# A change to a kernel

A Trainium2 kernel in raw Bass. Each change is traced through the code before it is run; then its result is given, and at the end why.

## The inputs

From the reference program:

~~~python
D_MODEL = 2048
BATCH = 1
SEQ = 256
DEPTH = 2
PLE_DIM = 256
POOL_EXPAND = 2
E_POOL = POOL_EXPAND * D_MODEL
POOL_WINDOWS = (2, 4, 8, 16)
N_POOL_GROUPS = len(POOL_WINDOWS)
G_POOL = E_POOL // N_POOL_GROUPS
N_HEADS = D_MODEL // 128
Q_RANK = 512
KV_RANK = 512
NOPE_DIM = 128
ROPE_DIM = 64
V_DIM = 128
QK_DIM = NOPE_DIM + ROPE_DIM
E_MLA = N_HEADS * V_DIM
ROPE_THETA = 10000.0
Q_BLOCK = 128
SM_SCALE = QK_DIM ** -0.5
NEG_INF = -1e30
EPS = 1e-6
N_POOL_LAYERS = (DEPTH + 1) // 2
N_MLA_LAYERS = DEPTH // 2
MLA_IN_DIM = Q_RANK + KV_RANK + ROPE_DIM + E_MLA
DEPTH_2 = 1
MEM_LEN = 256
HEAD_DIM = 64
A_WIDTH = 3 * D_MODEL // 8
A_HEADS = A_WIDTH // HEAD_DIM
A_PATTERNS = ((128, 1), (512, 4), (2048, 16))
B_WIDTH = D_MODEL // 4
B_HEADS = B_WIDTH // HEAD_DIM
BLOCK_Q = 128
C_HEADS = 4
C_VW = 3 * D_MODEL // 8
C_DV = C_VW // C_HEADS
C_DK = C_DV // 2
C_KW = C_HEADS * C_DK
C_GATE_RANK = 16
C_GATE_TAU = 16.0
C_CHUNK = 64
MIX_WIDTH = A_WIDTH + B_WIDTH + C_VW
def setup_inputs(seed=0):
    out = dict(first_inputs(seed))
    for name, value in second_inputs(seed + 1).items():
        if name != "x":
            out[name + "_2"] = value
    return out
def setup_inputs(seed=0):
    import zlib
    import numpy as np
    out = dict(_drawn_inputs(seed))
    spreads = {}
    factors = {'pool_scale': 2.949,
     'mla_q_norm': 4.87,
     'mla_kv_norm': 3.716,
     'ple_norm': 8.0,
     'mem_norm_2': 8.0,
     'f_bias_2': 64.0,
     'c_gate_b_2': 7.554,
     'c_norm_2': 5.779,
     'norm_cross_2': 8.0,
     'conv_b_2': 38.233,
     'norm_ffn_2': 8.0}
    for name, (base, spread) in spreads.items():
        noise = np.random.default_rng([zlib.crc32(name.encode()), seed]).standard_normal(out[name].shape)
        drawn = base * np.exp(spread * noise) if base else spread * noise
        out[name] = __import__('jax').numpy.asarray(drawn.astype(out[name].dtype))
    for name, factor in factors.items():
        out[name] = (out[name] * factor).astype(out[name].dtype)
    return out
~~~

## The kernel

This version passes the check below. Parts that the changes do not touch are left out, as marked.

~~~python
# ... lines 1 to 4 stand in the diff
from concourse import mybir
F32, F32R, I32 = mybir.dt.float32, mybir.dt.float32r, mybir.dt.int32
ACT = mybir.ActivationFunctionType
ALU = mybir.AluOpType
AXX = mybir.AxisListType.X
D = 2048
T = 256
KT = D // 128
# ... lines 13 to 16 left out
HEADS = 16
Q_RANK = KV_RANK = 512
NOPE, ROPE, VD = 128, 64, 128
A_W, B_W, C_KW, C_VW = 768, 512, 384, 768
A_H, B_H, C_H, C_DK, C_DV = 12, 8, 4, 96, 192
Z_W = 3 * A_W + 3 * B_W + B_H + 2 * C_KW + 2 * C_VW + 16
Z_QA, Z_KA, Z_VA = 0, A_W, 2 * A_W
Z_QB, Z_KB, Z_VB = 3 * A_W, 3 * A_W + B_W, 3 * A_W + 2 * B_W
# ... lines 25 to 33 left out
MASKED = -1e30
MIN_W = (Q_RANK + KV_RANK + ROPE + D) // 7
# ... lines 36 to 40 left out
LINEARS = [("pool", 160, 24), ("pool_out", 64, 4), ("proj0", 4, 4), ("gate0", 32, 4), ("mla_in", 56, 7), ("uq", 12, 6),
# ... lines 42 to 44 left out
CHUNKS_END = {n: sum(c for _, _, c in LINEARS[:k + 1]) for k, (n, _, _) in enumerate(LINEARS)}
# ... lines 46 to 52 left out
GAIN = {name: 128 * t + sum(n for _, n in tile[:k]) for t, tile in enumerate(GAIN_TILES) for k, (name, _) in enumerate(tile)}
def shape_constants():
    s, t = np.arange(128)[:, None], np.arange(256)[None, :]
    ident = np.eye(128, dtype=np.float32)
# ... lines 57 to 64 left out
    causal = np.where(s + 128 - t >= 0, 0.0, MASKED).astype(np.float32)
# ... lines 66 to 88 left out
    trio = np.concatenate([(a <= b), np.ones((128, 128), bool)], 1).astype(np.float32)
    freq = (10000.0 ** (-np.arange(0, ROPE, 2, dtype=np.float32) / np.float32(ROPE))).astype(np.float32)
# ... lines 91 to 96 stand in the diff
    def at(self, name, k=0):
        v = self.n.get(name, 0) + k
        return self.reg * self.per[name] + v if self.reg is not None and self.per.get(name) else v
    def add(self, name, k=1):
        self.n[name] = self.n.get(name, 0) + k
    @contextmanager
    def loop(self, reg, turns, **per):
        begin = dict(self.n)
        self.reg, self.per = reg, per
        yield
        got = {k: v - begin.get(k, 0) for k, v in self.n.items() if v != begin.get(k, 0)}
        assert got == {k: v for k, v in per.items() if v}, f"loop counts {got}, said {per}"
        for k, v in got.items():
            self.n[k] = begin.get(k, 0) + turns * v
        self.reg, self.per = None, {}
# ... lines 112 to 116 left out
def build(nc, a, out):
# ... lines 118 to 120 left out
    def S(name):
        if name not in sems:
            sems[name] = ctx.enter_context(nc.semaphore(name))
        return sems[name]
    base = (nc.sbuf_base + 63) // 64 * 64
    limit = nc.sbuf_usable_end
    def at(name, off, shape, dt=F32):
        size = int(np.prod(shape[1:])) * 4
        assert base + off + size <= limit, (name, base + off + size - limit)
        return nc.alloc_sbuf_tensor_at(name, shape, dt, offset=base + off)[:]
# ... lines 131 to 139 left out
    ident = fixed("identity", [128, 128])
    gain = fixed("gain_columns", [128, 512])
    causal = fixed("causal_mask", [128, 256])
    junk = fixed("junk", [128, 512])
    sums = fixed("square_sums", [128, 16, 2, 4])
# ... lines 145 to 150 left out
    def arena(name, off, shape, dt=F32):
        return at(name, A0 + off, shape, dt)
# ... lines 153 to 173 left out
    kpt = arena("k_pe_T", 41472, [64, T])
    gm = arena("mla_gate", 42496, [128, 2, D])
    qt = arena("mla_q", 58880, [128, 2, HEADS * 192])
    kv = arena("mla_kv", 83456, [128, 2, HEADS * 256])
# ... lines 178 to 186 left out
    posf = arena("positions_f", 112672, [128, 2])
    freqs = arena("rope_freq", 112704, [128, 32])
# ... lines 189 to 196 stand in the diff
    LG_ = [arena(f"logits{j}", 7680 * j + 5632, [128, 512]) for j in range(4)]
    assert 7680 * 4 <= 32768
    nmx = arena("neg_max", 30720, [128, 4, 2])
    psm = arena("prob_sum", 30752, [128, 4, 2])
    prc = arena("prob_scale", 30784, [128, 4, 2])
    KVM = 115456 - 512
    memt = arena("mem_tokens", 32768, [128, 2, D])
    kvm = arena("mem_kv", KVM, [128, 2, 1024])
    relb = arena("rel_bias", 32768, [128, A_H, T])
    Z0 = 32768 + A_H * T * 4
# ... lines 207 to 212 stand in the diff
    glt = arena("gl_T", MIX0 + 6272, [17, T])
    w2a = arena("gate_w2", MIX0 + 7296, [17, C_KW])
    trio = arena("running_sum", MIX0 + 8832, [128, 256])
    relone = arena("rel_onehot", MIX0 + 9856, [33, 384])
    relrow = arena("rel_rows", MIX0 + 11392, [A_H, 384])
    flip = arena("flip", MIX0 + 12928, [128, 128])
    reltab = arena("rel_table", MIX0 + 13440, [33, A_H])
    fbias = arena("f_bias", MIX0 + 13504, [128, B_H])
    lf8 = arena("log_forget", MIX0 + 13536, [128, 2, B_H])
    crow, ncrow = junk[0:B_H, 0:256], junk[0:B_H, 256:512]
    ck2 = arena("forget_k", 32768, [2, B_H, T])
    cq2 = arena("forget_q", 40960, [2, B_H, T])
    dmat = arena("gla_sums", Z0 + 4096, [128, 9, 128])
    gmask = arena("gla_masks", Z0 + 4 * Z_W, [128, 8, 128])
    cnb = arena("c_norm", Z0 + 4 * Z_W + 4096, [128, C_DV])
    assert 4096 + 9 * 512 <= 3 * A_W * 4 and 4096 + C_DV * 4 <= 3 * A_W * 4
    gq = arena("gla_q_T", 0, [96, C_H, T])
    gk = arena("gla_k_T", 4096, [96, C_H, T])
# ... lines 231 to 236 left out
    cqt = arena("cross_q", 32768, [128, 2, 512])
    cot = arena("cross_out", 36864, [128, 2, 512])
# ... lines 239 to 246 left out
    ps = ctx.enter_context(nc.psum_tensor("ps", [128, 8, 512], F32))[:]
    def MM(s, tt):
        return ps[:, 2 * s + tt, :]
    def TB(b):
        return ps[:, 4 + b, :]
# ... lines 252 to 268 left out
    def products(eng, linear, more=0):
        eng.wait_ge(S("w_used"), UNITS_END[linear] + RING + more)
    def evacuated(eng, linear):
        for back in (2, 1):
            c = CHUNKS_END[linear] - back
            eng.wait_ge(S(f"mm_free{c % 2}"), c // 2 + 2)
# ... lines 275 to 282 stand in the diff
            eng.wait_ge(S(f"t_free{b}"), (t.n["bank"] - b + 3) // 4 + 1)
    def gated(eng, n, chunks=4):
        eng.wait_ge(S("gated"), 2 + 4 * n + chunks)
    AT = {"mla": 0, "a": 16, "b": 28, "cross": 36, "end": 40}
    def heads_done(eng, before):
        eng.wait_ge(S("at_done"), AT[before] + 4)
# ... lines 289 to 293 left out
    def load_gains(eng, tiles, sem):
        for n in tiles:
            at_row = 0
# ... lines 297 to 313 stand in the diff
    @block.sync
    def _(sp):
        t = Tally()
        def unit(src, kts, width):
            slot = t.n.get("unit", 0) % RAW
            sp.wait_ge(S("w_lo"), t.at("unit", 1))
            if t.reg is not None:
                sp.sem_inc(S("units_begun"), 1)
            n = len(kts) * width
            dst = raw[:, slot, 0:n].rearrange("p (k n) -> p k n", n=width)
            sp.dma_start(dst, src).then_inc(S(f"raw_full{slot}"), 16)
            t.add("unit")
        def chunk(w, nkt, col, width=512):
            for kts in units_of(nkt, width):
                unit(w[:, kts[0]:kts[-1] + 1, bass.ds(col, width)], kts, width)
        def load(dst, src, sem):
            sp.dma_start(dst, src).then_inc(S(sem), 16)
        for tt in range(2):
            load(h[:, tt, :], a["x"][0, tt * 128:(tt + 1) * 128, :], "h_in")
        load(band.rearrange("p w n -> p (w n)"), a["c_band"], "band_in")
        with sp.Fori(0, WB) as g, t.loop(g, WB, unit=UNITS_POOL):
# ... lines 335 to 341 left out
        with sp.Fori(0, 2) as g, t.loop(g, 2, unit=32):
            for c in range(2):
                chunk(w_pout, 32, g * 1024 + c * 512)
        def columns(w, col=0):
# ... lines 346 to 357 left out
        with sp.Fori(0, 2) as g, t.loop(g, 2, unit=8):
# ... lines 359 to 364 left out
        for col, width in Z_FIRST:
            chunk(w_in2, KT, col, width)
        with sp.Fori(0, 2) as g, t.loop(g, 2, unit=16):
            for c in range(2):
                chunk(w_in2, KT, g * 2 * ZW + (c + 4) * ZW, ZW)
        for col, width in Z_LAST:
            chunk(w_in2, KT, col, width)
        chunk(w_out2, KT, 0)
        sp.wait_ge(S("at_L"), AT["b"])
        sp.wait_ge(S("at_stage"), AT["b"])
        load(ck2[0:1, :, :].rearrange("o h t -> o (h t)"), ncrow, "forget_in")
        load(ck2[1:2, :, :].rearrange("o h t -> o (h t)"), a["c_ones"], "forget_in")
        load(cq2[0:1, :, :].rearrange("o h t -> o (h t)"), a["c_ones"], "forget_in")
        load(cq2[1:2, :, :].rearrange("o h t -> o (h t)"), crow, "forget_in")
        for c in range(1, NCH):
            chunk(w_out2, KT, c * 512)
        chunk(w_cq, KT, 0)
        for c in range(NCH):
            chunk(w_co, 4, c * 512)
        with sp.Fori(0, 10) as g, t.loop(g, 10, unit=16):
# ... lines 385 to 391 left out
        for c in range(2):
            sp.wait_ge(S("final"), c + 1)
            load(out[0, c * 128:(c + 1) * 128, :], fout[:, c, :], "out_done")
        sp.wait_ge(S("out_done"), 32)
    @block.tensor
    def _(pe):
        t = Tally()
        pe.sem_inc(S("w_used"), RING)
# ... lines 400 to 405 left out
        def to_bank(src, f0, tiles=2):
# ... lines 407 to 412 left out
        def xpose(src, nkt, ready=None):
# ... lines 414 to 424 left out
        def chunk(xhi, xlo, nkt, width=512, ready=None):
# ... lines 426 to 428 left out
            for kts in units:
                slot = t.n.get("unit", 0) % RING
                pe.wait_ge(S("w_lo"), t.at("unit", RAW + 1))
                for n, k in enumerate(kts):
# ... lines 433 to 436 left out
                    for tt in range(2):
                        tok = slice(tt * 128, tt * 128 + 128)
                        dst = MM(s, tt)[:, 0:width]
# ... lines 440 to 447 left out
        def first_chunk(src, source_ready=None, width=512):
            first = t.n["bank"]
# ... lines 450 to 462 left out
        def linear(src, source_ready=None):
# ... lines 464 to 485 left out
        with pe.Fori(0, WB) as g, t.loop(g, WB, unit=UNITS_POOL, chunk=6, set0=3, set1=3, bank=8, bank0=2, bank1=2,
                                         bank2=2, bank3=2):
            for c in range(3):
                chunk(xh, xl, KT, ready=ready if c == 0 else None)
                if c == 1:
                    before = [(f"mm_free{s}", t.at(f"set{s}", 1)) for s in range(2)]
# ... lines 492 to 505 left out
            before = []
# ... lines 507 to 509 left out
            for c in range(2):
                pe.wait_ge(S(before[c][0]), before[c][1])
# ... lines 512 to 517 left out
        def layer_end(n, ready_ple):
            for c in range(NCH):
                chunk(ph, pl, 2, ready=ready_ple if c == 0 else None)
            linear(h, lambda g: pe.wait_ge(S(f"h_post{n}"), g // 2 + 1))
# ... lines 522 to 527 left out
        for tt in range(2):
# ... lines 529 to 535 left out
            chunk(qlh, qll, 4, ready=ready_q if c == 0 else None)
# ... lines 537 to 590 stand in the diff
        linear(gm)
# ... lines 592 to 598 left out
        pe.matmul(TB(b)[0:A_H, 0:384], reltab, relone, start=True, stop=True).then_inc(S("t_full"), 1)
        first_chunk(h, lambda g: gated(pe, 1, g // 2 + 1), Z_FIRST[0][1])
        chunk(xh, xl, KT, Z_FIRST[1][1])
        for n in range(A_H // 2):
            if n == 0:
                pe.wait_ge(S("rel_in"), 16 * A_H)
            b = take_bank()
            pe.matmul(TB(b), flip, relb[:, 2 * n:2 * n + 2, :].rearrange("p h n -> p (h n)"), start=True, stop=True).then_inc(S("t_full"), 1)
# ... lines 607 to 609 left out
        for tt in range(2):
# ... lines 611 to 614 left out
        for tt in range(2):
            b = take_bank()
            pe.matmul(TB(b)[:, 0:C_KW], glt[:, tt * 128:tt * 128 + 128], w2a, start=True, stop=True).then_inc(S("t_full"), 1)
# ... lines 618 to 620 left out
        pe.matmul(TB(b)[0:B_H, 0:256], lf8[:, 0, :], trio, start=True, stop=False)
        pe.matmul(TB(b)[0:B_H, 128:256], lf8[:, 1, :], trio[:, 0:128], start=False, stop=True).then_inc(S("t_full"), 1)
        chunk(xh, xl, KT, ZW)
# ... lines 624 to 633 stand in the diff
                for tt in range(2):
                    last = pe.transpose(TB(b)[0:C_DK, m * 256 + tt * 128:m * 256 + tt * 128 + 128],
# ... lines 636 to 649 left out
        for tt in range(2):
            b = take_bank()
            tok = slice(tt * 128, tt * 128 + 128)
# ... lines 653 to 668 left out
        for hd in range(C_H):
# ... lines 670 to 672 left out
            last = pe.matmul(ps[:, hd, C_DV:2 * C_DV], gat[:, 1, hd, :], v1, start=False, stop=True)
        last.then_inc(S("gla_o"), 1)
# ... lines 675 to 682 stand in the diff
            chunk(xh, xl, 4, ready=ready if c == 0 else None)
        first_chunk(h, lambda g: chunk_out(pe, "co", g // 2))
# ... lines 685 to 697 left out
        with pe.Fori(0, 9) as g, t.loop(g, 9, unit=16, chunk=2, set0=1, set1=1, bank=4, bank0=1, bank1=1, bank2=1, bank3=1):
# ... lines 699 to 708 left out
    def _(act):
        t = Tally()
        def hi(k):
            for _ in range(k):
                u = t.n.get("unit", 0)
                if t.reg is not None or u < TOTAL_UNITS:
                    slot = u % RAW
                    full = 16 * (u // RAW + 1)
                    act.wait_ge(S(f"raw_full{slot}"), t.reg * (t.per["unit"] * 16 // RAW) + full if t.reg is not None else full)
                    act.wait_ge(S("w_used"), t.at("unit", 1))
                    act.activation(w_hi[:, u % RING, :], raw[:, slot, :], ACT.Copy).then_inc(S("w_hi"), 1)
# ... lines 720 to 726 left out
        def skip(units):
            hi(units)
            t.add("chunk")
        def xpose_hi(dst, nkt, g0=None):
            for g in range(nkt // 2):
# ... lines 732 to 735 left out
                else:
                    for k in range(2):
                        last = act.activation(dst[:, 2 * g + k, :], bank[:, k * 256:k * 256 + 256], ACT.Copy,
                                              scale=gain[:, g0 + 2 * g + k:g0 + 2 * g + k + 1])
                last.then_inc(S("x_hi"), 1)
                t.add("bank")
        def square(src, dst, scale=1.0, width=512):
            if t.n.get("junk"):
                act.wait_ge(S("junk_written"), t.at("junk"))
            act.activation(junk[:, 0:width], src, ACT.Square, scale=scale, accum_out=dst).then_inc(S("junk_written"), 1)
            t.add("junk")
        def squares(src, slot):
# ... lines 748 to 751 left out
            act.sem_inc(S(f"sums{slot}"), 1)
        def first_chunk(g0=None, src=None, slot=None):
# ... lines 754 to 759 left out
            if src is not None:
                act.wait_ge(S("junk_written"), t.at("junk"))
                act.sem_inc(S(f"sums{slot}"), 1)
# ... lines 763 to 772 left out
        def read_out(s, dst, func=ACT.Copy, scale=None, width=512):
# ... lines 774 to 798 left out
        with act.Fori(0, WB) as g, t.loop(g, WB, unit=UNITS_POOL, chunk=6, bank=8):
# ... lines 800 to 807 left out
            for c in range(2):
                for k2 in range(2):
                    b = t.n["bank"] % 4
                    act.wait_ge(S("t_full"), t.at("bank", 1))
                    for k in range(2):
                        f = c * 4 + 2 * k2 + k
                        last = act.activation(y32[:, bass.ds(g * 8 + f, 1), :].rearrange("p o n -> p (o n)"),
                                              TB(b)[:, k * 256:k * 256 + 256], ACT.Copy,
                                              scale=gain[:, bass.ds(g * 8 + (GAIN["pool_scale"] + f), 1)])
# ... lines 817 to 820 left out
        for n in range(4):
            act.activation(yh[:, 8 * n:8 * n + 8, :], y32[:, 8 * n:8 * n + 8, :], ACT.Copy).then_inc(S("y_hi"), 1)
# ... lines 823 to 842 left out
        for tt in range(2):
# ... lines 844 to 847 left out
        for tt in range(2):
# ... lines 849 to 853 left out
        for tt in range(2):
# ... lines 855 to 858 left out
        for c in range(4):
            col = c * MIN_W + MIN_W - more - ROPE
# ... lines 861 to 865 left out
        act.activation(kpt, TB(b)[0:64, 0:256], ACT.Copy).then_inc(S(f"t_free{b}"), 1)
# ... lines 867 to 871 left out
        for c in range(6):
            read_out(chunk(2), lambda tt: qt[:, tt, c * 512:(c + 1) * 512], scale=4)
# ... lines 874 to 901 stand in the diff
            mixer_chunk(chunk(8) if c else first_chunk(), 6, c)
# ... lines 903 to 920 left out
        for hd in range(A_H):
# ... lines 922 to 933 left out
        act.activation(la, la, ACT.Exp, scale=-1.0).then_inc(S("gate_exp"), 1)
# ... lines 935 to 939 left out
        with act.Fori(0, 2) as g, t.loop(g, 2, unit=16, chunk=2):
            for c in range(2):
# ... lines 942 to 949 stand in the diff
            b = t.n["bank"] % 4
            act.activation(gq[:, hd, :], TB(b)[0:C_DK, 0:256], ACT.Copy, scale=C_DK ** -0.5)
            act.activation(gk[:, hd, :], TB(b)[0:C_DK, 256:512], ACT.Copy).then_inc(S(f"t_free{b}"), 1)
# ... lines 953 to 960 left out
        for tt in range(2):
# ... lines 962 to 965 left out
        for tt in range(2):
# ... lines 967 to 969 left out
        act.sem_inc(S("gla_squares"), 1)
# ... lines 971 to 973 left out
        for c in range(1, NCH):
# ... lines 975 to 981 stand in the diff
            skip(2)
        products(act, "co")
# ... lines 984 to 994 left out
        with act.Fori(0, 9) as g, t.loop(g, 9, unit=16, chunk=2, conv=1, bank=4):
            up_turn(512, 512)
        up_turn(512, 384)
        for n in range(4):
            act.wait_ge(S("y_pairs"), 2 * n + 2)
            act.activation(fyh[:, 8 * n:8 * n + 8, :], fy[:, 8 * n:8 * n + 8, :], ACT.Copy).then_inc(S("fy_hi"), 1)
# ... lines 1001 to 1004 left out
        for n in range(4, 6):
            k = slice(8 * n, min(8 * n + 8, FKT))
            act.activation(fyh[:, k, :], fy[:, k, :], ACT.Copy).then_inc(S("fy_hi"), 1)
# ... lines 1008 to 1013 left out
    def _(dve):
        t = Tally()
        dve.sem_inc(S("w_lo"), RAW)
        for name in ("mm_free0", "mm_free1", "t_free0", "t_free1", "t_free2", "t_free3"):
            dve.sem_inc(S(name), 1)
        dve.sem_inc(S("gated"), 2)
        dve.sem_inc(S("at_done"), 4)
        dve.sem_inc(S("at_PTE"), 4)
        def link(ins):
            ins.then_inc(S("dve_chain"), 1)
            t.add("chain")
            dve.wait_ge(S("dve_chain"), t.at("chain"))
# ... lines 1026 to 1039 left out
        def skip(units):
            lo(units)
            t.add("chunk")
        def xpose_lo(dst, hi_part, nkt, g0=None):
# ... lines 1044 to 1070 left out
        def mean(slot, width, cols=NCH):
# ... lines 1072 to 1077 left out
        def norm(slot, width=D):
# ... lines 1079 to 1085 left out
        for tt in range(2):
# ... lines 1087 to 1103 left out
        with dve.Fori(0, WB) as g, t.loop(g, WB, unit=UNITS_POOL, chunk=6, bank=8, xh=4):
# ... lines 1105 to 1108 left out
            for c in range(2):
                s = chunk(4)
                if c == 0:
                    for k in range(2):
                        dve.wait_ge(S(f"mm_free{k}"), t.reg * 3 + (t.n["chunk"] - 1) // 2 + 1)
# ... lines 1114 to 1179 left out
        last = rope(kpe[:, :, 0:32], kpe[:, :, 32:64], rc_cos, rc_sin, [x[:, :, 0, :] for x in (ra, rb, rc_, rd)])
        last.then_inc(S("k_roped"), 1)
        t.add("bank")
        xpose_lo(qll, qlh, 4, GAIN["q_norm"])
# ... lines 1184 to 1231 stand in the diff
            skip(8)
        layer_end(1, 6, "mla_out")
# ... lines 1234 to 1244 left out
        for tt in range(2):
            dve.wait_ge(S("t_full"), t.at("bank", 1))
            b = t.n["bank"] % 4
            dve.tensor_copy(la[:, tt, 0:C_KW], TB(b)[:, 0:C_KW]).then_inc(S(f"t_free{b}"), 1)
# ... lines 1249 to 1255 left out
        dve.tensor_scalar(lf8, lgd[:, :, C_KW:C_KW + B_H], 8.0, None, ALU.mult).then_inc(S("log_forget"), 1)
# ... lines 1257 to 1260 left out
        for _ in Z_LAST:
            skip(8)
# ... lines 1263 to 1270 stand in the diff
            dve.wait_ge(S("t_full"), t.at("bank", 1))
            b = t.n["bank"] % 4
            src = TB(b).rearrange("p (h n) -> p h n", h=C_H)
            if first:
                ins = dve.tensor_tensor(gat[:, tt], src, gmask[:, 0, :].unsqueeze(1).broadcast_to([128, C_H, 128]), ALU.mult)
# ... lines 1276 to 1281 left out
        for tt in range(2):
            attn_part(tt, 0, True)
        banks_read(dve, t)
        def decayed(lv):
            dve.wait_ge(S("gla_e"), lv + 1)
            dve.tensor_tensor(gqs[lv % 2], gq, ge[lv % 2], ALU.mult)
            dve.tensor_tensor(gks[lv % 2], gk, ge[lv % 2], ALU.mult).then_inc(S("gla_s"), 1)
# ... lines 1289 to 1296 left out
        for tt in range(2):
            last = dve.tensor_copy(oc[:, tt], ps[:, 0:4, tt * C_DV:(tt + 1) * C_DV])
        link(last)
        dve.sem_inc(S("gla_out_read"), 1)
        dve.wait_ge(S("gla_squares"), 1)
        dve.tensor_scalar(cst[:, 0, :], cst[:, 0, :], 1.0 / C_DV, EPS, ALU.mult, ALU.add).then_inc(S("gla_ms"), 1)
        dve.wait_ge(S("gla_root"), 1)
        link(dve.reciprocal(cst[:, 2, :], cst[:, 1, :]))
        def gla_norm(g):
# ... lines 1306 to 1308 left out
            if g == 1:
                dve.wait_ge(S("rc_gate"), 1)
                mc = mix[:, :, A_W + B_W:D]
                dve.tensor_tensor(mc, mc, oc.rearrange("p t h n -> p t (h n)"), ALU.mult).then_inc(S("mix_ready"), 1)
# ... lines 1313 to 1319 left out
        add_chunk(s, 0)
# ... lines 1321 to 1327 stand in the diff
        first_chunk(GAIN["ffn"], 11)
        def up_turn(width, tile, then, units=8):
# ... lines 1330 to 1337 left out
            col = lambda name, k: gain[:, bass.ds(tile + (GAIN[name] + k), 1)]
# ... lines 1339 to 1352 left out
            dve.sem_inc(S(f"t_free{(b0 + 1) % 4}"), 1)
            dve.sem_inc(S("conv_done"), 1)
# ... lines 1355 to 1360 left out
            for k2 in range(2):
                n = min(2, nt - 2 * k2)
                b = t.n["bank"] % 4
                ins = dve.tensor_tensor(fy[:, bass.ds(tile + 2 * k2, n), :], fcv[:, 2 * k2:2 * k2 + n, :],
# ... lines 1365 to 1368 left out
            dve.sem_inc(S(f"t_free{b}"), 1)
            t.add("pair")
        with dve.Fori(0, 9) as g, t.loop(g, 9, unit=16, chunk=2, chain=3, bank=4, conv=1, pair=1):
# ... lines 1372 to 1387 left out
        for tt in range(2):
            dve.scalar_tensor_tensor(fout[:, tt, :], h[:, tt, :], rstd[:, 12, tt:tt + 1], fgain, ALU.mult, ALU.mult)\
               .then_inc(S("final"), 1)
# ... lines 1391 to 1411 stand in the diff
            products(pool, "pool" if n == 0 else "ukv", 8)
            load(pgain, a["post_norm"][n:n + 1, :].broadcast_to([128, D]), f"post_gain_in{n}")
        load(posi, a["positions"].rearrange("o (t p) -> p (o t)", p=128), "pos_in")
        load(freqs, a["c_freq"].broadcast_to([128, 32]), "pos_in")
        load_gains(pool, (1, 2, 3), "rows_in1")
# ... lines 1417 to 1425 stand in the diff
        pool.memset(reltab, 1.0).then_inc(S("ones_set"), 1)
        pool.memset(glt, 1.0).then_inc(S("ones_set"), 1)
# ... lines 1428 to 1430 left out
        load(reltab[0:BUCKETS, :], a["rel_table_2"], "rel_tables")
        load(w2a[0:16, :], a["c_gate_w2_2"][0], "hyb_in")
# ... lines 1433 to 1456 stand in the diff
_INS = ["x", "p", "positions", "pre_norm", "post_norm", "pool_w_in", "pool_w_group", "pool_scale", "pool_w_out", "mla_w_in",
        "mla_q_norm", "mla_w_uq", "mla_kv_norm", "mla_w_ukv", "mla_w_out", "ple_norm", "ple_w_gate", "ple_w_proj", "mem_2",
# ... lines 1459 to 1474 left out
~~~

## The check

Each version is built for the chip and then run in the instruction-level simulator with its race detector on. The run must end, and the outputs must be finite and agree with the reference within bounds. A version can fail by a data race, a semaphore race, a deadlock, NaN or inf, wrong values, a read of memory that it has not written, or a refusal by the build. The simulator fills memory that was never written with NaN and refuses most reads of bytes that still belong to an earlier tile.

## Change 1, to the kernel above

~~~diff
--- before.py
+++ after.py
@@ -1,4 +1,5 @@
 import math
+from collections import namedtuple
 from contextlib import ExitStack, contextmanager
 import numpy as np
 import concourse.bass as bass
@@ -91,6 +92,7 @@
     return {"ident": ident, "flip": np.ascontiguousarray(ident[::-1]), "band": band.reshape(128, 4 * 384), "causal": causal, "rel": rel, "decay": decay,
             "masks": masks, "trio": trio, "freq": freq[None, :],
             "ones": np.ones((1, B_H * T), np.float32)}
+Attention = namedtuple("Attention", "name heads d dv keys0")
 class Tally:
     def __init__(self):
         self.n, self.reg, self.per = {}, None, {}
@@ -189,8 +191,11 @@
     ang = arena("angle", 112896, [128, 2, 32])
     turns_ = arena("angle_turns", 113152, [128, 2, 32])
     red = arena("angle_reduced", 113408, [128, 2, 32])
-    SQ = [arena(f"q_staged{j}", 7680 * j, [128, 2, 192]) for j in range(4)]
-    SK = [arena(f"k_staged{j}", 7680 * j + 1536, [128, 2, 128]) for j in range(4)]
+    MLA_STAGE = [32768, 35328, 37888, 118784]
+    SQ = {"mla": [arena(f"q_staged{j}", MLA_STAGE[j], [128, 2, 192]) for j in range(4)],
+          "cross": [arena(f"cross_q_staged{j}", 7680 * j, [128, 2, 128]) for j in range(4)]}
+    SK = {"mla": [arena(f"k_staged{j}", MLA_STAGE[j] + 1536, [128, 2, 128]) for j in range(4)],
+          "cross": [arena(f"cross_k_staged{j}", 7680 * j + 1024, [128, 2, 128]) for j in range(4)]}
     QK = [arena(f"qk_T{j}", 7680 * j + 2560, [128, 2, T]) for j in range(4)]
     PTS = [arena(f"p_T{j}", 7680 * j + 2560, [128, 4, 128]) for j in range(4)]
     QP = [arena(f"q_pe_T{j}", 7680 * j + 4608, [64, T]) for j in range(4)]
@@ -207,6 +212,9 @@
     z = arena("z", Z0, [128, 2, Z_W])
     MIX0 = Z0 + 2 * Z_W * 4
     mix = arena("mixed", MIX0, [128, 2, D])
+    hyb_stage = [MIX0 + 4 * (A_W + B_W) + 1024 * j for j in range(3)] + [MIX0 + 4 * D + 4 * (A_W + B_W)]
+    SQ["a"] = SQ["b"] = [arena(f"hybrid_q_staged{j}", hyb_stage[j], [128, 2, 64]) for j in range(4)]
+    SK["a"] = SK["b"] = [arena(f"hybrid_k_staged{j}", hyb_stage[j] + 512, [128, 2, 64]) for j in range(4)]
     lgd = arena("log_decay", 110784, [128, 2, 392])
     la = arena("gate_abs", MIX0, [128, 2, 392])
     lm = arena("gate_min", MIX0 + 3136, [128, 2, 392])
@@ -275,8 +283,8 @@
     def gate_columns_out(eng):
         for n in (CHUNKS_END["ckv"], CHUNKS_END["ckv"] + 1):
             eng.wait_ge(S(f"mm_free{n % 2}"), n // 2 + 2)
-    def chunk_out(eng, linear, c):
-        n = CHUNKS_END[linear] - 4 + c
+    def chunk_out(eng, linear, c, of=4):
+        n = CHUNKS_END[linear] - of + c
         eng.wait_ge(S(f"mm_free{n % 2}"), n // 2 + 2)
     def banks_read(eng, t):
         for b in range(4):
@@ -297,17 +305,24 @@
             for name, r in GAIN_TILES[n]:
                 eng.dma_start(rows[at_row:at_row + r, n, :], vectors[name].rearrange("(r c) -> r c", c=128)).then_inc(S(sem), 16)
                 at_row += r
-    def over_heads(eng, t, heads, step, behind=0, **per_turn):
-        for j in range(4):
-            step(j, lambda b: j - b if j >= b else None)
-        t.add("at", 4)
-        if heads > 4:
-            with eng.Fori(0, heads // 4 - 1) as i, t.loop(i, heads // 4 - 1, at=4, **per_turn):
-                for j in range(4):
-                    step(j, lambda b: i * 4 + (4 + j - b))
-                t.add("at", 4)
+    MLA = Attention("mla", HEADS, NOPE, VD, 128)
+    DILATED = Attention("a", A_H, 64, 64, 128)
+    FORGETTING = Attention("b", B_H, 64, 64, 128)
+    CROSS = Attention("cross", 4, 128, 128, 256)
+    def over_heads(eng, t, parts, step, behind=0, **per_turn):
+        before = None
+        for part in parts:
+            for j in range(4):
+                step(j, lambda b: (part, j - b) if j >= b else before and (before, before.heads + j - b))
+            t.add("at", 4)
+            if part.heads > 4:
+                with eng.Fori(0, part.heads // 4 - 1) as i, t.loop(i, part.heads // 4 - 1, at=4, **per_turn):
+                    for j in range(4):
+                        step(j, lambda b: (part, i * 4 + (4 + j - b)))
+                    t.add("at", 4)
+            before = part
         for j in range(behind):
-            step(j, lambda b: heads + j - b if b > j else None)
+            step(j, lambda b: (before, before.heads + j - b) if b > j else None)
     def slot(j, b):
         return (j - b) % 4
     block = ctx.enter_context(nc.Block())
@@ -537,54 +552,61 @@
         with pe.Fori(0, 2) as g, t.loop(g, 2, unit=8, chunk=4, set0=2, set1=2):
             for c in range(4):
                 chunk(klh, kll, 4, ready=ready_kv if c == 0 else None)
-        def attention(heads, d, dv, v_src, keys0=128, pe_part=False, forget=False):
+        V = {"mla": lambda kb, hd: kv[:, kb, bass.ds(hd * 256 + 128, 128)],
+             "a": lambda kb, hd: z[:, kb, bass.ds(hd * 64 + Z_VA, 64)],
+             "b": lambda kb, hd: z[:, kb, bass.ds(hd * 64 + Z_VB, 64)],
+             "cross": lambda kb, hd: kvm[:, kb, bass.ds(hd * 128 + 512, 128)]}
+        def attention(parts, chunks):
             def step(j, head):
-                if head(3) is not None:
-                    s = slot(j, 3)
+                if head(3):
+                    s, (at, hd) = slot(j, 3), head(3)
                     pe.wait_ge(S("at_P"), t.at("at", j - 2))
-                    for n in range((keys0 + 256) // 128):
+                    for n in range((at.keys0 + 256) // 128):
                         last = pe.transpose(TB(s)[:, n * 128:n * 128 + 128], LG_[s][:, n * 128:n * 128 + 128], ident)
                     last.then_inc(S("at_PT"), 1)
-                if head(0) is not None:
-                    s = slot(j, 0)
-                    B, A = TB(s), ps[:, s, :]
+                if head(0):
+                    s, (at, hd) = slot(j, 0), head(0)
+                    B, A, q_st, k_st = TB(s), ps[:, s, :], SQ[at.name][s], SK[at.name][s]
                     pe.wait_ge(S("at_stage"), t.at("at", 1 + j))
                     pe.wait_ge(S("at_PTE"), t.at("at", 1 + j))
                     pe.wait_ge(S("at_done"), t.at("at", 1 + j))
                     pe.sem_inc(S("heads_begun"), 1)
                     for tt in range(2):
-                        pe.transpose(B[0:d, tt * 128:tt * 128 + 128], SQ[s][:, tt, 0:d], ident)
-                        if pe_part:
-                            pe.transpose(A[0:64, tt * 128:tt * 128 + 128], SQ[s][:, tt, 128:192], ident)
-                        last = pe.transpose(B[0:d, 256 + tt * 128:384 + tt * 128], SK[s][:, tt, 0:d], ident)
+                        pe.transpose(B[0:at.d, tt * 128:tt * 128 + 128], q_st[:, tt, 0:at.d], ident)
+                        if at is MLA:
+                            pe.transpose(A[0:ROPE, tt * 128:tt * 128 + 128], q_st[:, tt, NOPE:NOPE + ROPE], ident)
+                        last = pe.transpose(B[0:at.d, 256 + tt * 128:384 + tt * 128], k_st[:, tt, 0:at.d], ident)
                     last.then_inc(S("at_T"), 1)
-                if head(3) is not None:
-                    s = slot(j, 3)
+                if head(3):
+                    s, (at, hd) = slot(j, 3), head(3)
                     pe.wait_ge(S("at_PTE"), t.at("at", 4 + j - 2))
                     n = 0
-                    for q, nb in enumerate((keys0 // 128, 2)):
+                    for q, nb in enumerate((at.keys0 // 128, 2)):
                         for kb in range(nb):
-                            last = pe.matmul(ps[:, s, q * dv:q * dv + dv], PTS[s][:, n, :], v_src(kb, head(3)),
+                            last = pe.matmul(ps[:, s, q * at.dv:q * at.dv + at.dv], PTS[s][:, n, :], V[at.name](kb, hd),
                                              start=kb == 0, stop=kb == nb - 1)
                             n += 1
                     last.then_inc(S("at_O"), 1)
-                if head(1) is not None:
-                    s = slot(j, 1)
+                if head(1):
+                    s, (at, hd) = slot(j, 1), head(1)
+                    if t.reg is None and t.n.get("at", 0) == AT[parts[0].name] and j == 1:
+                        evacuated(pe, chunks)
                     pe.wait_ge(S("at_TE"), t.at("at", j))
-                    for q, (c0, nk) in enumerate(((0, keys0), (keys0, 256))):
+                    for q, (c0, nk) in enumerate(((0, at.keys0), (at.keys0, 256))):
                         dst, tok = ps[:, s, c0:c0 + nk], slice(q * 128, q * 128 + 128)
-                        if forget:
-                            pe.matmul(dst, QP[s][0:2, tok], ck2[:, bass.ds(head(1), 1), 0:nk].rearrange("p o n -> p (o n)"),
+                        if at is FORGETTING:
+                            pe.matmul(dst, QP[s][0:2, tok], ck2[:, bass.ds(hd, 1), 0:nk].rearrange("p o n -> p (o n)"),
                                       start=True, stop=False)
-                        if pe_part:
-                            pe.matmul(dst, QP[s][0:64, tok], kpt[:, 0:nk], start=True, stop=False)
-                        last = pe.matmul(dst, QK[s][0:d, 0, tok], QK[s][0:d, 1, 0:nk], start=not (forget or pe_part), stop=True)
+                        if at is MLA:
+                            pe.matmul(dst, QP[s][0:ROPE, tok], kpt[:, 0:nk], start=True, stop=False)
+                        last = pe.matmul(dst, QK[s][0:at.d, 0, tok], QK[s][0:at.d, 1, 0:nk],
+                                         start=at is not FORGETTING and at is not MLA, stop=True)
                     last.then_inc(S("at_S"), 1)
             banks_read(pe, t)
-            over_heads(pe, t, heads, step, behind=3)
+            over_heads(pe, t, parts, step, behind=3)
             pe.wait_ge(S("at_done"), t.at("at", 4))
-        pe.wait_ge(S("mla_ready"), 1)
-        attention(HEADS, 128, VD, lambda kb, hd: kv[:, kb, bass.ds(hd * 256 + 128, 128)], pe_part=True)
+        evacuated(pe, "ukv")
+        attention([MLA], "ukv")
         pe.wait_ge(S("ple_in1"), 16)
         xpose(ptok, 2)
         ready_ple = last_banks(1)
@@ -624,10 +646,7 @@
         columns(turns=2, width=ZW)
         for _, width in Z_LAST:
             chunk(xh, xl, KT, width)
-        evacuated(pe, "z")
-        attention(A_H, 64, 64, lambda kb, hd: z[:, kb, bass.ds(hd * 64 + Z_VA, 64)])
-        pe.wait_ge(S("forget_in"), 64)
-        attention(B_H, 64, 64, lambda kb, hd: z[:, kb, bass.ds(hd * 64 + Z_VB, 64)], forget=True)
+        attention([DILATED, FORGETTING], "z")
         for hd in range(C_H):
             b = take_bank()
             for m, c0 in enumerate((Z_QC, Z_KC)):
@@ -675,8 +694,7 @@
         pe.wait_ge(S("gla_out_read"), 1)
         linear(mix, lambda g: pe.wait_ge(S("mix_ready"), 1) if g == (A_W + B_W) // 256 else None)
         first_chunk(h, lambda g: chunk_out(pe, "out2", g // 2))
-        evacuated(pe, "cq")
-        attention(4, 128, 128, lambda kb, hd: kvm[:, kb, bass.ds(hd * 128 + 512, 128)], keys0=256)
+        attention([CROSS], "cq")
         xpose(cot, 4)
         ready = last_banks(2)
         for c in range(NCH):
@@ -874,28 +892,28 @@
         with act.Fori(0, 2) as g, t.loop(g, 2, unit=8, chunk=4):
             for c in range(4):
                 read_out(chunk(2), lambda tt: kv[:, tt, bass.ds(g * 2048 + c * 512, 512)], scale=5)
-        def attention(heads, d, keys0=128, pe_part=False):
+        def attention(parts):
             def step(j, head):
-                if head(3) is not None:
-                    s = slot(j, 3)
+                if head(3):
+                    s, (at, hd) = slot(j, 3), head(3)
                     act.wait_ge(S("at_PT"), t.at("at", j - 2))
-                    act.activation(PTS[s].rearrange("p k n -> p (k n)")[:, 0:keys0 + 256], TB(s)[:, 0:keys0 + 256], ACT.Copy)\
+                    act.activation(PTS[s].rearrange("p k n -> p (k n)")[:, 0:at.keys0 + 256], TB(s)[:, 0:at.keys0 + 256], ACT.Copy)\
                        .then_inc(S("at_PTE"), 1)
-                if head(0) is not None:
-                    s = slot(j, 0)
+                if head(0):
+                    s, (at, hd) = slot(j, 0), head(0)
                     act.wait_ge(S("at_T"), t.at("at", 1 + j))
-                    if pe_part:
-                        act.activation(QP[s], ps[0:64, s, 0:256], ACT.Copy)
-                    act.activation(QK[s][0:d], TB(s)[0:d, :].rearrange("p (m n) -> p m n", m=2), ACT.Copy).then_inc(S("at_TE"), 1)
-                if head(2) is not None:
-                    s = slot(j, 2)
+                    if at is MLA:
+                        act.activation(QP[s], ps[0:ROPE, s, 0:256], ACT.Copy)
+                    act.activation(QK[s][0:at.d], TB(s)[0:at.d, :].rearrange("p (m n) -> p m n", m=2), ACT.Copy).then_inc(S("at_TE"), 1)
+                if head(2):
+                    s, (at, hd) = slot(j, 2), head(2)
                     act.wait_ge(S("at_L"), t.at("at", j - 1))
-                    for q, (c0, n) in enumerate(((0, keys0), (keys0, 256))):
+                    for q, (c0, n) in enumerate(((0, at.keys0), (at.keys0, 256))):
                         last = act.activation(LG_[s][:, c0:c0 + n], LG_[s][:, c0:c0 + n], ACT.Exp, bias=nmx[:, s, q:q + 1],
                                               accum_out=psm[:, s, q:q + 1])
                     last.then_inc(S("at_P"), 1)
-            over_heads(act, t, heads, step, behind=3)
-        attention(HEADS, 128, pe_part=True)
+            over_heads(act, t, parts, step, behind=3)
+        attention([MLA])
         heads_done(act, "a")
         xpose_hi(ph, 2)
         for c in range(NCH):
@@ -942,8 +960,7 @@
                 z_out(chunk(8), g * 2 * ZW + (c + 4) * ZW, ZW)
         for col, width in Z_LAST:
             z_out(chunk(8), col, width)
-        attention(A_H, 64)
-        attention(B_H, 64)
+        attention([DILATED, FORGETTING])
         heads_done(act, "cross")
         for hd in range(C_H):
             act.wait_ge(S("t_full"), t.at("bank", 1))
@@ -975,7 +992,7 @@
             skip(8)
         products(act, "out2")
         read_out(first_chunk(GAIN["cross"], h, 10), lambda tt: cqt[:, tt, :], scale=10)
-        attention(4, 128, keys0=256)
+        attention([CROSS])
         heads_done(act, "end")
         xpose_hi(xh, 4)
         for c in range(NCH):
@@ -1184,48 +1201,51 @@
         xpose_lo(kll, klh, 4, GAIN["kv_norm"])
         for c in range(6):
             skip(2)
-        with dve.Fori(0, 2) as g, t.loop(g, 2, unit=8, chunk=4):
-            for c in range(4):
-                skip(2)
+        skip(2)
+        skip(2)
         evacuated(dve, "uq")
         q4 = qt.rearrange("p t (h e) -> p t h e", e=192)
         for tt in range(2):
             cos, sin = (x[:, tt, :].unsqueeze(1).broadcast_to([128, HEADS, 32]) for x in (rc_cos, rc_sin))
             last = rope(q4[:, tt, :, 128:160], q4[:, tt, :, 160:192], cos, sin, [x[:, tt] for x in (ra, rb, rc_, rd)])
-        link(last)
-        evacuated(dve, "ukv")
-        products(dve, "ukv")
-        dve.sem_inc(S("mla_ready"), 2)
-        def attention(heads, dv, scale, mask, put, keys0=128):
+            last.then_inc(S("q_roped"), 1)
+            skip(2)
+            skip(2)
+        skip(2)
+        skip(2)
+        def attention(parts):
             def step(j, head):
-                if head(3) is not None:
-                    s = slot(j, 3)
+                if head(3):
+                    s, (at, hd) = slot(j, 3), head(3)
                     dve.wait_ge(S("at_O"), t.at("at", j - 2))
                     link(dve.reciprocal(prc[:, s, :], psm[:, s, :]))
                     for q in range(2):
-                        last = put(q, head(3), ps[:, s, q * dv:q * dv + dv], prc[:, s, q:q + 1])
+                        src, scale = ps[:, s, q * at.dv:q * at.dv + at.dv], prc[:, s, q:q + 1]
+                        if at is MLA:
+                            gate = gm[:, q, bass.ds(hd * VD, VD)]
+                            last = dve.scalar_tensor_tensor(gate, src, scale, gate, ALU.mult, ALU.mult)
+                        else:
+                            dst, col = {"a": (mix, 0), "b": (mix, A_W), "cross": (cot, 0)}[at.name]
+                            last = dve.tensor_scalar(dst[:, q, bass.ds(hd * at.dv + col, at.dv)], src, scale, None, ALU.mult)
                     last.then_inc(S("at_done"), 1)
-                if head(1) is not None:
-                    s = slot(j, 1)
+                if head(1):
+                    s, (at, hd) = slot(j, 1), head(1)
                     dve.wait_ge(S("at_S"), t.at("at", j))
-                    for q, (c0, nk) in enumerate(((0, keys0), (keys0, 256))):
+                    scale = (NOPE + ROPE if at is MLA else at.d) ** -0.5
+                    for q, (c0, nk) in enumerate(((0, at.keys0), (at.keys0, 256))):
                         src, dst = ps[:, s, c0:c0 + nk], LG_[s][:, c0:c0 + nk]
-                        if mask is None:
+                        if at is CROSS:
                             last = dve.tensor_scalar(dst, src, scale, None, ALU.mult)
                         else:
-                            last = dve.scalar_tensor_tensor(dst, src, scale, mask(head(1))[:, 256 - nk:256], ALU.mult, ALU.add)
+                            mask = relb[:, bass.ds(hd, 1), :].rearrange("p o n -> p (o n)") if at is DILATED else causal
+                            last = dve.scalar_tensor_tensor(dst, src, scale, mask[:, 256 - nk:256], ALU.mult, ALU.add)
                     link(last)
-                    for q, (c0, nk) in enumerate(((0, keys0), (keys0, 256))):
+                    for q, (c0, nk) in enumerate(((0, at.keys0), (at.keys0, 256))):
                         last = dve.reduce_max(nmx[:, s, q:q + 1], LG_[s][:, c0:c0 + nk], AXX, negate=True)
                     last.then_inc(S("at_L"), 1)
-            over_heads(dve, t, heads, step, behind=3, chain=8)
-        def into(dst, dv, col):
-            return lambda q, hd, src, r: dve.tensor_scalar(dst[:, q, bass.ds(hd * dv + col, dv)], src, r, None, ALU.mult)
-        def gated_into(q, hd, src, r):
-            g = gm[:, q, bass.ds(hd * VD, VD)]
-            return dve.scalar_tensor_tensor(g, src, r, g, ALU.mult, ALU.mult)
+            over_heads(dve, t, parts, step, behind=3, chain=8)
         dve.wait_ge(S("causal_in"), 16)
-        attention(HEADS, VD, (NOPE + ROPE) ** -0.5, lambda hd: causal, gated_into)
+        attention([MLA])
         xpose_lo(pl, ph, 2)
         first_chunk()
         for c in range(1, NCH):
@@ -1263,8 +1283,7 @@
         evacuated(dve, "z")
         products(dve, "z")
         banks_read(dve, t)
-        attention(A_H, 64, 0.125, lambda hd: relb[:, bass.ds(hd, 1), :].rearrange("p o n -> p (o n)"), into(mix, 64, 0))
-        attention(B_H, 64, 0.125, lambda hd: causal, into(mix, 64, A_W))
+        attention([DILATED, FORGETTING])
         t.add("bank", C_H)
         dve.wait_ge(S("gla_in"), 48)
         def attn_part(tt, lv, first=False):
@@ -1321,7 +1340,7 @@
         for c in range(1, NCH):
             add_chunk(chunk(8), c * 512)
         first_chunk(GAIN["cross"], 10)
-        attention(4, 128, 128 ** -0.5, None, into(cot, 128, 0), keys0=256)
+        attention([CROSS])
         xpose_lo(xl, xh, 4)
         for c in range(NCH):
             add_chunk(chunk(2), c * 512)
@@ -1391,21 +1410,24 @@
     @block.gpsimd
     def _(pool):
         t = Tally()
-        def stage(heads, d, q_src, k_src, q_cols=None, rows_src=None):
+        Q = {"mla": lambda hd: qt[:, :, bass.ds(hd * 192, 192)], "a": lambda hd: z[:, :, bass.ds(hd * 64 + Z_QA, 64)],
+             "b": lambda hd: z[:, :, bass.ds(hd * 64 + Z_QB, 64)], "cross": lambda hd: cqt[:, :, bass.ds(hd * 128, 128)]}
+        K = {"mla": lambda hd: kv[:, :, bass.ds(hd * 256, 128)], "a": lambda hd: z[:, :, bass.ds(hd * 64 + Z_KA, 64)],
+             "b": lambda hd: z[:, :, bass.ds(hd * 64 + Z_KB, 64)], "cross": lambda hd: kvm[:, :, bass.ds(hd * 128, 128)]}
+        def stage(part, first=None):
             def step(j, head):
-                s = slot(j, 0)
-                if head(4) is None:
-                    if j == 0:
-                        pool.wait_ge(S("at_done"), t.at("at", 4))
-                elif rows_src is not None:
+                s, (at, hd) = slot(j, 0), head(0)
+                if first and not head(4):
+                    first(j)
+                if at is FORGETTING and head(4):
                     pool.wait_ge(S("at_S"), t.at("at", j - 3))
-                else:
+                elif head(4) or t.n.get("at"):
                     pool.wait_ge(S("at_T"), t.at("at", j - 3))
-                pool.tensor_copy(SQ[s][:, :, 0:q_cols or d], q_src(head(0)))
-                if rows_src is not None:
-                    pool.tensor_copy(QP[s][0:2, :], rows_src(head(0)))
-                pool.tensor_copy(SK[s][:, :, 0:d], k_src(head(0))).then_inc(S("at_stage"), 1)
-            over_heads(pool, t, heads, step)
+                pool.tensor_copy(SQ[at.name][s], Q[at.name](hd))
+                if at is FORGETTING:
+                    pool.tensor_copy(QP[s][0:2, :], cq2[:, bass.ds(hd, 1), :].rearrange("p o n -> p (o n)"))
+                pool.tensor_copy(SK[at.name][s], K[at.name](hd)).then_inc(S("at_stage"), 1)
+            over_heads(pool, t, [part], step)
         def load(dst, src, sem):
             pool.dma_start(dst, src).then_inc(S(sem), 16)
         def layer_end(n):
@@ -1417,9 +1439,13 @@
         load(causal, a["c_causal"], "causal_in")
         load(ptok, tokens(a["p"][0, 0]), "ple_in0")
         layer_end(0)
-        pool.wait_ge(S("mla_ready"), 2)
+        products(pool, "proj0")
         load(ptok, tokens(a["p"][1, 0]), "ple_in1")
-        stage(HEADS, 128, lambda hd: qt[:, :, bass.ds(hd * 192, 192)], lambda hd: kv[:, :, bass.ds(hd * 256, 128)], q_cols=192)
+        def first_mla(j):
+            if j == 0:
+                pool.wait_ge(S("q_roped"), 2)
+            chunk_out(pool, "ukv", j // 2, of=8)
+        stage(MLA, first_mla)
         layer_end(1)
         load(memt, tokens(a["mem_2"][0]), "mem_in")
         gated(pool, 1)
@@ -1433,24 +1459,19 @@
         load(w2a[16:17, :], a["c_gate_b_2"], "hyb_in")
         load(fbias, a["f_bias_2"].broadcast_to([128, B_H]), "hyb_in")
         load(trio, a["c_trio"], "hyb_in")
-        products(pool, "z")
-        evacuated(pool, "z")
-        stage(A_H, 64, lambda hd: z[:, :, bass.ds(hd * 64 + Z_QA, 64)], lambda hd: z[:, :, bass.ds(hd * 64 + Z_KA, 64)])
+        stage(DILATED, lambda j: chunk_out(pool, "z", 5, of=13))
+        stage(FORGETTING, lambda j: pool.wait_ge(S("forget_in"), 64))
         heads_done(pool, "b")
         load(gmask.rearrange("p l n -> p (l n)"), a["c_masks"], "gla_in")
         load(dmat.rearrange("p l n -> p (l n)"), a["c_decay"], "gla_in")
         load(cnb, a["c_norm_2"].broadcast_to([128, C_DV]), "gla_in")
-        pool.wait_ge(S("forget_in"), 64)
-        stage(B_H, 64, lambda hd: z[:, :, bass.ds(hd * 64 + Z_QB, 64)], lambda hd: z[:, :, bass.ds(hd * 64 + Z_KB, 64)],
-              rows_src=lambda hd: cq2[:, bass.ds(hd, 1), :].rearrange("p o n -> p (o n)"))
         pool.wait_ge(S("gla_in"), 48)
         pool.wait_ge(S("rc_silu"), 1)
         mc8 = mix[:, :, A_W + B_W:D].rearrange("p t (h n) -> p t h n", n=C_DV)
         for tt in range(2):
             last = pool.tensor_tensor(mc8[:, tt], mc8[:, tt], cnb.unsqueeze(1).broadcast_to([128, C_H, C_DV]), ALU.mult)
         last.then_inc(S("rc_gate"), 1)
-        evacuated(pool, "cq")
-        stage(4, 128, lambda hd: cqt[:, :, bass.ds(hd * 128, 128)], lambda hd: kvm[:, :, bass.ds(hd * 128, 128)])
+        stage(CROSS, lambda j: evacuated(pool, "cq"))
         products(pool, "up")
         load(fgain, a["norm_final_2"].unsqueeze(0).broadcast_to([128, D]), "final_gain_in")
     ctx.close()
~~~

### Trace

Step 1. Hunks in order, no judgement.
- Import of `namedtuple`; the `Attention` type.
- `SQ`/`SK` become dictionaries: MLA slots at 32768, 35328, 37888, 118784; cross slots stay at 7680*j.
- Hybrid slots inside `mix`, at MIX0+5120+1024*j and MIX0+13312.
- `chunk_out` gains `of`.
- `over_heads` takes a list of parts and runs the pipeline across a part border.
- PE attention: `attention([DILATED, FORGETTING], "z")` is one pipeline; `evacuated` moves to j == 1; the PE wait on `forget_in` goes; `mla_ready` goes.
- ACT attention: same merge.
- DVE: the ukv skips are unrolled around the rope, `q_roped` is added, and the attention body is merged with chain=8.
- Pool: `stage` has a `first` callback; `ptok` loads after `products(pool, "proj0")`; the gla loads move behind `stage(FORGETTING, ...)`.

Step 2. Sizes. An MLA slot is 2*192*4 = 1536 plus 2*128*4 = 1024, so 2560 bytes: 32768 to 35328 to 37888 to 40448, below `kpt` at 41472. The fourth ends at 121344, below the 123136 that `mem_kv` already reaches (114944+8192). The tenants of 32768..40448 and of 118784 in that phase are left out, so that overlap is not decided here.

Step 3. Do hybrid slots overwrite live data? They cover MIX0+5120..8192 and 13312..14336: parts of `lm`, `glt`, `w2a`, `flip`, `reltab`, `fbias`, `lf8`. Pool starts after `chunk_out(pool, "z", 5, of=13)`. On PE, the flip, `glt`/`w2a` and `lf8` products all stand before `chunk(xh, xl, KT, ZW)` at line 623, so a later z chunk's evacuation follows them, provided chunk 5 is past that line; Z_FIRST is printed only in part. The attention outputs go to columns 0..1279, bytes 0..5120 of a row, clear of the slots. Where ACT writes the silu into the C columns is left out.

Step 4. DVE skips. Old: 2 turns of 4, so 8. New: 2, then 2 for each of two tt, then 2, so 8 again. `q_roped` reaches 2, and Pool waits for 2. The wait on uq falls after two ukv skips, later than the uq units themselves, so it holds nothing that uq needs.

Step 5. MLA staging. For j = 0..3 `head(4)` is None, so `first_mla` waits for ukv chunk j//2, two heads of 256 columns each; this matches. Head 4 waits at_T >= 1, which PE posts only after `evacuated(pe, "ukv")`, so later kv columns are ready. Slot reuse: global head n waits for n-4 to be transposed. This closes.

Step 6. The truth tests. `head(b)` now returns a tuple or None, so `(part, 0)` is true and head 0 is not skipped. At the first part with `before` None, `before and (...)` gives None. The PE test `t.n.get("at", 0) == AT[parts[0].name]` fires at 16 for the hybrid, j == 1, ahead of the first score write into banks 0..3. Chain: two links per step, four steps, 8.

Step 7. The border between the parts. Can FORGETTING's first head be staged? Pool runs `stage(FORGETTING, lambda j: pool.wait_ge(S("forget_in"), 64))`. In j = 0, `head(4)` is None because Pool's `over_heads` gets `[part]` alone, so the wait on forget_in >= 64 precedes the copies and the 29th `at_stage` increment. At that point at_stage = 16+12 = 28.

Step 8. Who raises forget_in? Sync, in four loads of 16, after
`sp.wait_ge(S("at_L"), AT["b"])` and `sp.wait_ge(S("at_stage"), AT["b"])`, with `AT["b"]` = 28. This block is unchanged. The second wait is met. The first needs at_L = 28, the logits of the last dilated head (global 27, index 11). The reason for it is real: `ck2` at 32768 overlays `relb`, which DVE reads for that head. DVE gives at_L no initial increment; its initial increments on attention semaphores are only `at_done` and `at_PTE`.

Step 9. What raises at_L to 28? DVE's `head(1)` block for index 11. In `over_heads` with both parts, that is the step j = 0 of the FORGETTING part: `head(1)` = (DILATED, 12+0-1 = 11). It waits `at_S` >= t.at("at", 0) = 28.

Step 10. What raises at_S to 28? PE's `head(1)` block in the same step. The last dilated loop step is i = 1, j = 3: head(0) is index 1*4+4+3 = 11, head(1) is index 10, so at_S stands at 16+11 = 27 on leaving the loop. Then step j = 0 of FORGETTING runs in printed order:
- `head(3)`: index 9, waits at_P >= 26, transposes.
- `head(0)`: (FORGETTING, 0), `pe.wait_ge(S("at_stage"), t.at("at", 1 + j))`, which is 28+1 = 29.
- only later, `head(1)` with index 11, at_S to 28.

Step 11. Is at_P >= 26 attainable first? ACT reaches at_P 26 in its step j = 3 of the last dilated turn, waiting at_L >= 28+2-4 = 26, and DVE has given 27 there. PE therefore does arrive at the at_stage wait.

Step 12. The cycle: PE waits at_stage 29; Pool, before that increment, waits forget_in 64; Sync, before those loads, waits at_L 28; DVE, before that increment, waits at_S 28; PE posts that after its at_stage wait. Could another queue feed forget_in? All four loads stand in the Sync block, and 64 needs all four. Could PE reorder past the wait? The Trainium skill's TensorE page limits its reordering to pulling weight loads ahead, and matmuls stay in program order, so no. In the old code the dilated call ran its own `behind` steps, where index 11 was scored with no FORGETTING head in front of it; the merge removed that drain.

Step 13. Remaining places. `stage(CROSS, ...)` waits for the last two chunks up to and including cq's, and the cross slots match the old stride. Reuse of `QP` for later B heads waits at_S of four heads back, which is sound. Moving the gla loads after the B staging only delays them; `dmat` at Z0+4096 starts exactly where `cq2` ends (40960+8192 = 49152 = Z0+4096).

Step 14. Weighing. The unseen tenants of steps 2 and 3 leave possible overlaps, but nothing printed shows one. The cycle of step 12 depends on no timing: on every schedule PE, Pool, Sync and DVE stop at the border between dilated and forgetting heads, and ACT follows. The forecast is a deadlock.

Verdict before the run: it deadlocks (chance of passing: 3 in 100).

### Result

The version deadlocked.

~~~text
DeadlockException: Deadlock detected!
simulate(): machine quiescent with 29 timeline(s) still parked — deadlock:
  core 0 I-13885: parked on SemWait { wait: SyncWait { sync_type: semaphore, id: 136, ant_name: Some("at_T"), wait_mode: sem_ge_imm, wait_value: Some(29), wait_reg: None }, receive_overhead_ns: 8 }
  core 0 I-16634: parked on SemWait { wait: SyncWait { sync_type: semaphore, id: 141, ant_name: Some("at_O"), wait_mode: sem_ge_imm, wait_value: Some(26), wait_reg: None }, receive_overhead_ns: 7 }
[cut]
~~~

## Trying a fix

Step 12's cycle is confirmed. `at_T` 29 is ACT's wait in `head(0)` for the first forgetting head. `at_O` 26 is DVE's in `head(3)`, ahead of its `at_S` 28. Both PE posts follow the `at_stage` 29 wait, so the `head(0)` block must come last.

~~~diff
--- before.py
+++ after.py
@@ -565,17 +565,4 @@
                         last = pe.transpose(TB(s)[:, n * 128:n * 128 + 128], LG_[s][:, n * 128:n * 128 + 128], ident)
                     last.then_inc(S("at_PT"), 1)
-                if head(0):
-                    s, (at, hd) = slot(j, 0), head(0)
-                    B, A, q_st, k_st = TB(s), ps[:, s, :], SQ[at.name][s], SK[at.name][s]
-                    pe.wait_ge(S("at_stage"), t.at("at", 1 + j))
-                    pe.wait_ge(S("at_PTE"), t.at("at", 1 + j))
-                    pe.wait_ge(S("at_done"), t.at("at", 1 + j))
-                    pe.sem_inc(S("heads_begun"), 1)
-                    for tt in range(2):
-                        pe.transpose(B[0:at.d, tt * 128:tt * 128 + 128], q_st[:, tt, 0:at.d], ident)
-                        if at is MLA:
-                            pe.transpose(A[0:ROPE, tt * 128:tt * 128 + 128], q_st[:, tt, NOPE:NOPE + ROPE], ident)
-                        last = pe.transpose(B[0:at.d, 256 + tt * 128:384 + tt * 128], k_st[:, tt, 0:at.d], ident)
-                    last.then_inc(S("at_T"), 1)
                 if head(3):
                     s, (at, hd) = slot(j, 3), head(3)
@@ -603,4 +590,17 @@
                                          start=at is not FORGETTING and at is not MLA, stop=True)
                     last.then_inc(S("at_S"), 1)
+                if head(0):
+                    s, (at, hd) = slot(j, 0), head(0)
+                    B, A, q_st, k_st = TB(s), ps[:, s, :], SQ[at.name][s], SK[at.name][s]
+                    pe.wait_ge(S("at_stage"), t.at("at", 1 + j))
+                    pe.wait_ge(S("at_PTE"), t.at("at", 1 + j))
+                    pe.wait_ge(S("at_done"), t.at("at", 1 + j))
+                    pe.sem_inc(S("heads_begun"), 1)
+                    for tt in range(2):
+                        pe.transpose(B[0:at.d, tt * 128:tt * 128 + 128], q_st[:, tt, 0:at.d], ident)
+                        if at is MLA:
+                            pe.transpose(A[0:ROPE, tt * 128:tt * 128 + 128], q_st[:, tt, NOPE:NOPE + ROPE], ident)
+                        last = pe.transpose(B[0:at.d, 256 + tt * 128:384 + tt * 128], k_st[:, tt, 0:at.d], ident)
+                    last.then_inc(S("at_T"), 1)
             banks_read(pe, t)
             over_heads(pe, t, parts, step, behind=3)
~~~

At the border PE now posts `at_O` 26 and `at_S` 28 before it waits for `at_stage` 29. DVE can post `at_L` 28, Sync loads `ck2` and `cq2`, and Pool stages. The moved block keeps its slot guards, and the output and score blocks wait only on ACT's earlier posts. All counts stay. The remaining risk is a space overlap or semaphore race that the deadlock hid, since the tenants of the new staging slots are partly unprinted. Chance of passing: 77 in 100.

The patched version passed the check.

The pass confirms the cycle and its cure; no chip ran it. The hunk keeps one pipeline across the border, but puts each head's transposes behind output and scores in every part; only the border needed it. "must come last" is too strong: gating the forget rows later could also serve. "wait only on ACT's earlier posts" is loose. The output's `at_PTE` comes in ACT's same step, but before ACT's `at_T` wait, so it closes no new cycle. At j == 1 the score block also runs `evacuated(pe, chunks)`, which waits on `mm_free`; its increments stand in left-out lines, apart from DVE's initial one.

## Why change 1 failed

The rule comes from the code: each queue runs its waits in printed order, so an increment behind a wait that is never met never comes.

In the kernel before change 1 the dilated call ran its own `behind=3` steps, scoring head 11 before any B head was awaited.

A chip would hang too: the Trainium skill's hang page lists unsatisfiable semaphore waits as a cause (not run).

The trace in hindsight. The forecast was right, by the real cause. Steps 7 to 12 decided it, step 10 above all.

Step 8 names the wrong buffer as the reason for the count 28 in "`ck2` at 32768 overlays `relb`, which DVE reads for that head": `ck2` spans 32768 to 40960, heads 0 to 7. Head 11 starts at 44032, under `cq2`. The `at_L` wait for 28 is still needed, for `cq2`.

Steps 9 and 12 left out DVE's earlier `at_O` wait in head(3), before its `at_S` wait. The cycle still closes through PE's same `at_stage` wait.

Steps 2 and 3 rested on left-out tenants. The patched version keeps those slots and passes, which settles them for the simulator only.

To carry over. When two pipelined loops are merged so that one's drain overlaps the next one's start, follow each wait of the new start back to its increments. If one is given only by the old drain, and the queue that gives it meets the new wait before that drain step, that wait is never met.
